# A change to a kernel

A Trainium2 kernel in Tile for eight cores. Each change is traced through the code before it is run; then its result is given, and at the end why.

## The reference

~~~python
import math
import jax, jax.numpy as jnp
from jax import lax
import numpy as np
D_MODEL = 1024
BATCH = 1
SEQ = 1024
DEPTH = 2
N_A = DEPTH // 2
N_B = DEPTH - N_A
N_HEADS = 16
HEAD_DIM = D_MODEL // N_HEADS
CONV_W = 31
FFN_DIM = 2816
FFN_CONV_W = 3
PLE_DIM = 256
Q_BLOCK = 128
LN_EPS = 1e-5
DN_ALPHA = (2.0 * DEPTH) ** 0.25
DN_BETA = (8.0 * DEPTH) ** -0.25
kernel_name = "yoco_conformer_stickbreaking_hybrid"
def layer_norm(x, g, b):
    xf = x.astype(jnp.float32)
    mu = jnp.mean(xf, axis=-1, keepdims=True)
    var = jnp.mean(jnp.square(xf - mu), axis=-1, keepdims=True)
    y = (xf - mu) * lax.rsqrt(var + LN_EPS)
    return (y * g.astype(jnp.float32) + b.astype(jnp.float32)).astype(x.dtype)
def causal_dwconv(x, w, b):
    k = w.shape[0]
    y = lax.conv_general_dilated(
        x, w[:, None, :].astype(x.dtype), window_strides=(1,), padding=[(k - 1, 0)],
        dimension_numbers=("NWC", "WIO", "NWC"), feature_group_count=x.shape[-1])
    return y + b
def conformer_conv(x, pw1_w, pw1_b, dw_w, dw_b, ln_g, ln_b, pw2_w, pw2_b):
    h = x @ pw1_w + pw1_b
    a, g = jnp.split(h, 2, axis=-1)
    h = a * jax.nn.sigmoid(g)
    h = causal_dwconv(h, dw_w, dw_b)
    h = layer_norm(h, ln_g, ln_b)
    h = jax.nn.silu(h)
    return h @ pw2_w + pw2_b
def stick_breaking_attention(q, k, v):
    b, s, h, dh = q.shape
    nb = s // Q_BLOCK
    scale = 1.0 / math.sqrt(dh)
    kh = jnp.transpose(k, (0, 2, 1, 3))
    vh = jnp.transpose(v, (0, 2, 1, 3))
    qb = jnp.transpose(q.reshape(b, nb, Q_BLOCK, h, dh), (1, 0, 3, 2, 4))
    t0s = jnp.arange(nb, dtype=jnp.int32) * Q_BLOCK
    ts = jnp.arange(s, dtype=jnp.int32)
    def block(args):
        qblk, t0 = args
        z = jnp.einsum('bhqd,bhkd->bhqk', qblk, kh).astype(jnp.float32) * scale
        tq = t0 + jnp.arange(Q_BLOCK, dtype=jnp.int32)
        mask = ts[None, :] < tq[:, None]
        log_1m = jnp.where(mask, jax.nn.log_sigmoid(-z), 0.0)
        rev = lax.cumsum(log_1m, axis=3, reverse=True)
        log_a = jax.nn.log_sigmoid(z) + (rev - log_1m)
        a = jnp.where(mask, jnp.exp(log_a), 0.0)
        return jnp.einsum('bhqk,bhkd->bhqd', a.astype(vh.dtype), vh)
    out = lax.map(block, (qb, t0s))
    return jnp.transpose(out, (1, 0, 3, 2, 4)).reshape(b, s, h * dh)
def conv_gated_ffn(x, w_up, w_gate, conv_w, conv_b, w_down):
    u = x @ w_up
    g = causal_dwconv(x @ w_gate, conv_w, conv_b)
    return (jax.nn.silu(g) * u) @ w_down
def setup_float32(seed: int = 0) -> dict:
    key = jax.random.key(0)
    ks = jax.random.split(key, 32)
    D, F = D_MODEL, FFN_DIM
    def nrm(k, shape, scale):
        return jax.random.normal(k, shape, jnp.float32) * scale
    return {
        "x": nrm(ks[0], (BATCH, SEQ, D), 1.0),
        "p": nrm(ks[1], (DEPTH, BATCH, SEQ, PLE_DIM), 1.0),
        "a_pw1_w": nrm(ks[2], (N_A, D, 2 * D), D ** -0.5),
        "a_pw1_b": nrm(ks[3], (N_A, 2 * D), 0.02),
        "a_dw_w": nrm(ks[4], (N_A, CONV_W, D), CONV_W ** -0.5),
        "a_dw_b": nrm(ks[5], (N_A, D), 0.02),
        "a_ln_g": 1.0 + nrm(ks[6], (N_A, D), 0.02),
        "a_ln_b": nrm(ks[7], (N_A, D), 0.02),
        "a_pw2_w": nrm(ks[8], (N_A, D, D), D ** -0.5 * DN_BETA),
        "a_pw2_b": nrm(ks[9], (N_A, D), 0.02),
        "b_wq": nrm(ks[10], (N_B, D, D), D ** -0.5),
        "kv_wk": nrm(ks[11], (D, D), D ** -0.5),
        "kv_wv": nrm(ks[12], (D, D), D ** -0.5 * DN_BETA),
        "b_wo": nrm(ks[13], (N_B, D, D), D ** -0.5 * DN_BETA),
        "ln_mix_g": 1.0 + nrm(ks[14], (DEPTH, D), 0.02),
        "ln_mix_b": nrm(ks[15], (DEPTH, D), 0.02),
        "ffn_w_up": nrm(ks[16], (DEPTH, D, F), D ** -0.5),
        "ffn_w_gate": nrm(ks[17], (DEPTH, D, F), D ** -0.5),
        "ffn_conv_w": nrm(ks[18], (DEPTH, FFN_CONV_W, F), FFN_CONV_W ** -0.5),
        "ffn_conv_b": nrm(ks[19], (DEPTH, F), 0.02),
        "ffn_w_down": nrm(ks[20], (DEPTH, F, D), F ** -0.5 * DN_BETA),
        "ple_w_gate": nrm(ks[21], (DEPTH, D, D), D ** -0.5),
        "ple_w_proj": nrm(ks[22], (DEPTH, PLE_DIM, D), PLE_DIM ** -0.5 * DN_BETA),
        "ln_ffn_g": 1.0 + nrm(ks[23], (DEPTH, D), 0.02),
        "ln_ffn_b": nrm(ks[24], (DEPTH, D), 0.02),
    }
def reference_float32(x, p, a_pw1_w, a_pw1_b, a_dw_w, a_dw_b, a_ln_g, a_ln_b, a_pw2_w, a_pw2_b,
              b_wq, kv_wk, kv_wv, b_wo, ln_mix_g, ln_mix_b,
              ffn_w_up, ffn_w_gate, ffn_conv_w, ffn_conv_b, ffn_w_down,
              ple_w_gate, ple_w_proj, ln_ffn_g, ln_ffn_b):
    b, s, d = x.shape
    k_shared = None
    v_shared = None
    for i in range(DEPTH):
        if i < N_A:
            mix = conformer_conv(x, a_pw1_w[i], a_pw1_b[i], a_dw_w[i], a_dw_b[i],
                                 a_ln_g[i], a_ln_b[i], a_pw2_w[i], a_pw2_b[i])
        else:
            j = i - N_A
            if k_shared is None:
                k_shared = (x @ kv_wk).reshape(b, s, N_HEADS, HEAD_DIM)
                v_shared = (x @ kv_wv).reshape(b, s, N_HEADS, HEAD_DIM)
            q = (x @ b_wq[j]).reshape(b, s, N_HEADS, HEAD_DIM)
            mix = stick_breaking_attention(q, k_shared, v_shared) @ b_wo[j]
        x = layer_norm(DN_ALPHA * x + mix, ln_mix_g[i], ln_mix_b[i])
        ffn = conv_gated_ffn(x, ffn_w_up[i], ffn_w_gate[i], ffn_conv_w[i], ffn_conv_b[i], ffn_w_down[i])
        ple = jax.nn.sigmoid(x @ ple_w_gate[i]) * (p[i] @ ple_w_proj[i])
        x = layer_norm(DN_ALPHA * x + ffn + ple, ln_ffn_g[i], ln_ffn_b[i])
    return x
_drawn_inputs = setup_float32
def setup_float32(seed=0):
    import zlib
    import numpy as np
    out = dict(_drawn_inputs(seed))
    spreads = {}
    factors = {'a_pw1_b': 8.0,
     'a_dw_b': 6.757,
     'a_ln_g': 62.629,
     'a_ln_b': 66.828,
     'a_pw2_b': 23.549,
     'ffn_conv_b': 8.0}
    for name, (base, spread) in spreads.items():
        noise = np.random.default_rng([zlib.crc32(name.encode()), seed]).standard_normal(out[name].shape)
        drawn = base * np.exp(spread * noise) if base else spread * noise
        out[name] = __import__('jax').numpy.asarray(drawn.astype(out[name].dtype))
    for name, factor in factors.items():
        out[name] = (out[name] * factor).astype(out[name].dtype)
    return out
def setup_inputs():
    return {k: jnp.asarray(v).astype(jnp.bfloat16) for k, v in setup_float32(0).items()}
def reference(**inputs):
    out = reference_float32(**{k: v.astype(jnp.float32) for k, v in inputs.items()})
    return jax.tree.map(lambda v: v.astype(jnp.bfloat16), out)
~~~

## The kernel

This version passes the check below. Parts that the changes do not touch are left out, as marked.

~~~python
import numpy as np
import ml_dtypes
import concourse.bass as bass
from concourse import mybir
BF = mybir.dt.bfloat16
F32 = mybir.dt.float32
F16 = mybir.dt.float16
ACTF = mybir.ActivationFunctionType
OP = mybir.AluOpType
ALPHA = float((2.0 * 2) ** 0.25)
EPS = 1e-5
MASKV = -60000.0
D = 1024
TAPS = 31
FS = 352
# ... lines 16 to 29 left out
def _constants():
    i = np.arange(128)
    ident = np.eye(128)
# ... lines 33 to 36 left out
    cb = np.concatenate([ident, negl, negone, mask, mean], axis=1).astype(np.float32)
    pair = 0.5 * (i[:, None] % 64 == i[None, :] % 64)
    meanf = np.full((128, 128), 1.0 / D)
    neghalf = np.full((128, 64), -0.5)
    eps = np.concatenate([np.zeros((128, 1)), np.full((128, 1), EPS / 128)], axis=1)
    cf = np.concatenate([pair, meanf, neghalf, eps, np.ones((128, 128))], axis=1).astype(np.float32)
    return cb.astype(ml_dtypes.bfloat16), cf
def kernel(tc, ins, outs):
    nc = tc.nc
    G8 = [list(range(8))]
    out = outs[0]
    cb_np, cf_np = _constants()
    cb_d = nc.inline_tensor(cb_np, name="cst_b")
# ... lines 50 to 62 stand in the diff
        def sm(name):
# ... lines 64 to 70 stand in the diff
            else:
                t = U.tile([128, 2, D], BF, name=f"xtok{h}{q}", offset=q * 4096)
            o = h * 512 + q * 256
            nc.sync.dma_start(out=t[:], in_=ins["x"][0, o:o + 256, :].rearrange("(a p) d -> p a d", p=128))
# ... lines 75 to 80 stand in the diff
        for s in (1, 0):
# ... lines 82 to 96 stand in the diff
        maskt = cb[:, 3, :]
        meanw = cb[:, 4, :]
        pairf = cf[:, 0:128]
        meanf = cf[:, 128:256]
        neghalf = cf[:, 256:320]
        epsf = cf[:, 320:322]
        onesf = cf[:, 322:450]
        x0T = []
        def load_xT(h):
            xT = P.tile([128, 8, 512], BF, name=f"x0T{h}", tag=f"XA{h}")
            for q in range(2):
                ps = big(f"xtr{h}{q}")
                psb = ps[:].bitcast(BF).rearrange("p a b -> p (a b)").rearrange("p (a k t) -> p k a t", a=2, k=8)
                for a in range(2):
                    for k in range(8):
                        nc.tensor.transpose(psb[:, k, a, :], x_tok[h, q][:, a, k * 128:(k + 1) * 128], ident)
                dst = xT[:, :, q * 256:(q + 1) * 256].rearrange("p k (a t) -> p k a t", a=2)
                nc.vector.tensor_copy(dst[:, :, 0, :], psb[:, :, 0, :])
# ... lines 115 to 129 stand in the diff
        lngT = vT[:, 34:42]
        lnbT = vT[:, 42:50]
        def cw(l, k, m):
            c = 50 + m * 6 + l * 3 + k
            return vT[0:MW[m], c:c + 1]
        def cbias(l, m):
            c = 68 + m * 2 + l
            return vT[0:MW[m], c:c + 1]
        PT = 24
        diag = U2.tile([128, PT, 128], BF, name="diag", offset=8192)
        for k in range(PT):
            nc.vector.tensor_scalar(diag[:, k, :], ident, vT[:, k:k + 1], None, OP.mult)
        HGO = 8192 + PT * 256
        hg = U2.tile([128, 32 + 1024], BF, name="hg", offset=HGO)
        nc.vector.memset(hg[:, 0:32], 0.0)
        SGO = HGO + 2112
        def glu(h):
            ps = big(f"glu{h}")
            for s in (1, 0):
                for k in range(8):
                    nc.tensor.matmul(ps[:, s, :], pw1[:, k, s, :], x0T[h][:, k, :], start=(k == 0), stop=(k == 7))
            sg = U2.tile([128, 512], BF, name=f"sg{h}", tag="sg", offset=SGO)
            nc.scalar.activation(sg[:], ps[:, 1, :], ACTF.Sigmoid, bias=bg)
            nc.vector.scalar_tensor_tensor(
                hg[:, 32 + 512 * h:32 + 512 * h + 512], ps[:, 0, :], ba, sg[:], op0=OP.add, op1=OP.mult
# ... lines 155 to 157 left out
        hsend = []
        for h in range(2):
            t = P.tile([128, 3, 512], BF, name=f"hsend{h}")
            nc.gpsimd.memset(t[96:128, 2, :], 0.0)
            hsend.append(t)
        vrow2 = P.tile([128, 128], BF, name="vrow2")
        nc.vector.memset(vrow2[:], 0.0)
        for m in range(3):
            r0 = m * 6
            nc.gpsimd.dma_start(
                out=vrow2[r0:r0 + 6, 0:MW[m]],
                in_=ins["ffn_conv_w"].rearrange("l k f -> (l k) f")[:, m * 128:m * 128 + MW[m]],
# ... lines 170 to 177 stand in the diff
                out=pw2b[nh * 64:nh * 64 + 64, :], in_=ins["a_pw2_b"][0, nh * 512:nh * 512 + 512].partition_broadcast(64)
            )
        xres = []
        for h in range(2):
            t = U.tile([128, 512], BF, name=f"xres{h}", offset=31744 + 1024 * h)
            for nh in range(2):
                nc.sync.dma_start(
                    out=t[nh * 64:nh * 64 + 64, :],
                    in_=ins["x"][0, bass.ds(pid_sp * 64 + h * 512, 64), nh * 512:nh * 512 + 512],
                )
            xres.append(t)
        bc = {}
        def load_bc(nm):
            t = P.tile([128, 2, 512], BF, name=f"bc_{nm}")
            for nh in range(2):
                nc.sync.dma_start(
# ... lines 194 to 219 stand in the diff
        load_bc("ln_mix_b")
        ptok = U.tile([128, 2, 256], BF, name="ptok", offset=33792)
        for h in range(2):
            nc.sync.dma_start(
# ... lines 224 to 237 stand in the diff
            nc.gpsimd.tensor_scalar(t[:], xres[h][:], ALPHA, None, OP.mult)
            nc.gpsimd.tensor_tensor(t[:], t[:], pw2b[:], OP.add)
            r0.append(t)
        convps = {}
        def conv_dve(h):
            acc = U2.tile([128, 512], F32, name=f"acc{h}", tag="acc", bufs=2, offset=0)
            for k in range(PT, TAPS):
                o = 512 * h + k + 2
                if k == PT:
                    nc.vector.tensor_scalar(acc[:], hg[:, o:o + 512], vT[:, k:k + 1], dwb, OP.mult, OP.add)
# ... lines 248 to 252 left out
        def conv_pe(h, k0, k1):
            if k0 == 0:
                convps[h] = sm(f"dw{h}")
            for k in range(k0, k1):
                o = 512 * h + k + 2
                nc.tensor.matmul(convps[h][:], diag[:, k, :], hg[:, o:o + 512], start=(k == 0), stop=(k == PT - 1))
        def conv_fin(h, acc):
            hc = P.tile([128, 512], BF, name=f"hc{h}", tag=f"asend{h}")
            nc.vector.tensor_tensor(hc[:], acc[:], convps[h][:], OP.add)
# ... lines 262 to 300 stand in the diff
            nc.vector.bn_stats(st[:], y[:])
            mv = P.tile([128, 2], F32, name=f"mv{nm}", tag="mv", bufs=2)
            nc.vector.bn_aggr(mv[:], st[:])
            yield
            pp = sm(f"pp{nm}")
            nc.tensor.matmul(pp[:, 0:2], onesf, epsf, start=True, stop=False)
            nc.tensor.matmul(pp[:, 0:2], pairf, mv[:], start=False, stop=True)
            pv = P.tile([128, 2], F32, name=f"pv{nm}", tag="pv", bufs=2)
            nc.vector.tensor_copy(pv[:], pp[:, 0:2])
            dm = P.tile([128, 1], F32, name=f"dm{nm}", tag="dm", bufs=2)
            nc.vector.tensor_tensor(dm[:], mv[:, 0:1], pv[:, 0:1], OP.subtract)
            v = P.tile([128, 1], F32, name=f"v{nm}", tag="v", bufs=2)
            vi = nc.vector.scalar_tensor_tensor(v[:], dm[:], dm[:], pv[:, 1:2], op0=OP.mult, op1=OP.add)
            rs = P.tile([128, 1], F32, name=f"rs{nm}", tag="rs", bufs=2)
            nc.gpsimd.tensor_tensor(rs[:], v[:], neghalf[:, 0:1], OP.pow)
            yg = P.tile([128, 512], F32, name=f"yg{nm}", tag="yg", bufs=2)
            with tc.issue_after(vi.ins):
                nc.vector.scalar_tensor_tensor(yg[:], y[:], pv[:, 0:1], bc[gname][:, l, :], op0=OP.subtract, op1=OP.mult)
            xo = P.tile([128, 512], BF, name=f"xo{nm}", tag="xo", bufs=4)
            for q in range(2):
                nc.vector.scalar_tensor_tensor(
# ... lines 322 to 328 stand in the diff
            for f in range(4):
                nc.tensor.transpose(psb[:, f].rearrange("p a t -> p (a t)"), xo[:, f * 128:(f + 1) * 128], ident)
            xt = P.tile([128, 8, 64], BF, name=f"xt{nm}", tag=f"xt{h}", bufs=2)
            dst = xt[:].rearrange("p (a f) t -> p f a t", a=2)
            nc.vector.tensor_copy(dst, psb)
            return xt
        def allgather(cc, sem, dst, src):
            inc = cc.remote_dma_broadcast_einops(dst[:], src[:], remote_sem=sem, repeat="R p k t -> S p k (R t)")
            cc.wait_inc(sem, inc, acquire=[dst[:]])
        def a2a(cc, sem, dst, src):
            inc = cc.remote_dma_broadcast_einops(
                dst[:], src[:], remote_sem=sem, rearrange="R p (S t) -> S p R t", sizes={"t": 64}
            )
            cc.wait_inc(sem, inc, acquire=[dst[:]])
# ... lines 343 to 351 stand in the diff
            nc.scalar.copy(Gt[0:M, m, c0:c0 + 512], ps[0:M, 0, :])
            t0 = U2.tile([128, 512], BF, name=f"t0_{l}{h}{m}", tag="t0", bufs=2, offset=6400)
            nc.vector.tensor_scalar(t0[0:M], Gt[0:M, m, c0 - 2:c0 + 510], cw(l, 0, m), cbias(l, m), OP.mult, OP.add)
            t1 = U2.tile([128, 512], BF, name=f"t1_{l}{h}{m}", tag="t1", bufs=2, offset=6400 + 2048)
            nc.vector.scalar_tensor_tensor(
                t1[0:M], Gt[0:M, m, c0 - 1:c0 + 511], cw(l, 1, m), t0[0:M], op0=OP.mult, op1=OP.add
            )
            t2 = U2.tile([128, 512], BF, name=f"t2_{l}{h}{m}", tag="t2", bufs=2, offset=6400 + 4096)
            nc.vector.scalar_tensor_tensor(
                t2[0:M], Gt[0:M, m, c0:c0 + 512], cw(l, 2, m), t1[0:M], op0=OP.mult, op1=OP.add
            )
# ... lines 363 to 368 stand in the diff
            return Gt
        def a2a_h(cc, sem, HT, h):
            inc = cc.remote_dma_broadcast_einops(
                HT[:].rearrange("p r m t -> p (r m) t"), hsend[h][:], remote_sem=sem,
                rearrange="R p m (S t) -> S p (R m) t", sizes={"t": 64},
            )
            cc.wait_inc(sem, inc, acquire=[HT[:]])
        pT = P.tile([128, 2, 2, 128], BF, name="pT")
        def make_pT():
            for l in range(2):
                ps = sm(f"pT{l}")
                psb = ps[:].bitcast(BF)[:, 0:256].rearrange("p (k t) -> p k t", k=2)
                for k in range(2):
                    nc.tensor.transpose(psb[:, k, :], ptok[:, l, k * 128:(k + 1) * 128], ident)
                nc.vector.tensor_copy(pT[:, l], psb)
        def ple_r(l, h, xt, xo, plg, plp):
# ... lines 385 to 398 stand in the diff
                dnps[h] = big(f"dn{l}{h}")
            ps = dnps[h]
            for R in range(R0, R1):
                for m in range(3):
                    M = MW[m]
                    for nh in range(2):
                        nc.tensor.matmul(
                            ps[nh * 64:nh * 64 + 64, 0, :], HT[0:M, R, m, :], wd[R][0:M, m, nh * 512:nh * 512 + 512],
                            start=(R == 0 and m == 0), stop=(R == 7 and m == 2), skip_group_check=True,
                        )
# ... lines 409 to 412 left out
        def mix_out(l, h, lhs, w, resid):
            ps = big(f"mx{l}{h}")
            tok_mm(ps[:, 0, :], lhs, lambda k: w[:, k, :], 8)
            return add_res(f"m{l}{h}", resid, ps)
        xT, xo, r, ln, y = {}, {}, {}, {}, {}
        C1 = [P.tile([128, 8, 64], BF, name=f"C1{h}", tag=f"C{h}") for h in range(2)]
        X1 = [P.tile([128, 8, 512], BF, name=f"X1{h}", tag=f"XB{h}") for h in range(2)]
        with tc.collective(replica_groups=G8, shared_outs=[t[:] for t in C1 + X1], sems=4) as cc:
            s = cc.sems
            acc = conv_dve(0)
            conv_pe(0, 0, PT)
# ... lines 424 to 458 stand in the diff
            s = cc.sems
            ffn_m(0, 0, 1, X1[0], wug, Gt)
            ffn_m(0, 0, 2, X1[0], wug, Gt)
            a2a_h(cc, s[0], HT[0], 0)
# ... lines 463 to 480 stand in the diff
            uo = [0]
            def ut(shape, dt, name):
                n = int(np.prod(shape[1:])) * mybir.dt.size(dt)
                t = U.tile(shape, dt, name=name, offset=uo[0])
                uo[0] += (n + 63) // 64 * 64
                return t
            QT = ut([128, 1024], BF, "QT")
# ... lines 488 to 494 left out
            def qk(h):
                ps = big(f"qk{h}")
                for i in range(2):
# ... lines 498 to 501 left out
                    else:
                        nc.vector.tensor_copy(KT[:, 512 * h:512 * h + 512], ps[:, 1, :])
                    yield
            def vv(h):
                ps = sm(f"v{h}")
                for j in range(4):
                    for k in range(8):
                        nc.tensor.matmul(
                            ps[:, j * 128:(j + 1) * 128], X2[h][:, k, j * 128:(j + 1) * 128], wqkv[:, k, 2, :],
                            start=(k == 0), stop=(k == 7),
                        )
# ... lines 513 to 523 stand in the diff
        with tc.collective(replica_groups=G8, shared_outs=[t[:] for t in C2 + X3], sems=4) as cc:
            s = cc.sems
            def attn_sp(h):
# ... lines 527 to 529 left out
                def z_step(J):
                    c0 = max(0, 128 * J - 512 * h)
                    z = big(f"z{h}{J}")
                    for e in range(2):
                        nc.tensor.matmul(
                            z[:, e, c0:512], KT[e * 64:e * 64 + 64, J * 128:(J + 1) * 128],
                            QT[e * 64:e * 64 + 64, 512 * h + c0:512 * h + 512], start=True, stop=False,
                            skip_group_check=True,
# ... lines 538 to 544 left out
                def n_step(J):
                    c0 = max(0, 128 * J - 512 * h)
                    N = 512 - c0
                    diagb = 128 * J >= 512 * h
                    cs = c0 + 128 if diagb else c0
                    z, sp = zs[J], sps[J]
                    Sp = S[0]
                    for e in range(2):
                        nc.tensor.matmul(z[:, e, c0:512], negl, sp[:, e, c0:512], start=False, stop=Sp is None, skip_group_check=True)
                    if Sp is not None:
                        for e in range(2):
                            nc.tensor.matmul(z[:, e, cs:512], negone, Sp[:, e, cs:512], start=False, stop=True, skip_group_check=True)
                    if J > 0:
                        Sn = U.tile([128, 2, 512], BF, name=f"S{h}{J}", tag="S", bufs=2, offset=SB)
                        if Sp is None:
                            nc.vector.tensor_copy(Sn[:, :, c0:512], sp[:, :, c0:512])
                        else:
                            if diagb:
                                nc.vector.tensor_copy(Sn[:, :, c0:cs], sp[:, :, c0:cs])
                            nc.vector.tensor_tensor(Sn[:, :, cs:512], Sp[:, :, cs:512], sp[:, :, cs:512], OP.add)
                        S[0] = Sn
                    if h == 0:
# ... lines 567 to 580 stand in the diff
                nj = 4 * (h + 1)
                av = sm(f"av{h}")
                for J in range(nj):
                    c0 = max(0, 128 * J - 512 * h)
                    a = U.tile([128, 2, 512], BF, name=f"a{h}{J}", tag="a", bufs=3, offset=AB)
                    nc.scalar.activation(a[:, :, c0:512], Ws[h, J][:], ACTF.Exp)
                    for e in range(2):
                        nc.tensor.matmul(
                            av[e * 64:e * 64 + 64, c0:512], V[:, J, e * 64:e * 64 + 64], a[:, e, c0:512],
                            start=(J == 0), stop=(J == nj - 1), skip_group_check=True,
                        )
                    yield
                o = P.tile([128, 512], BF, name=f"at{h}", tag=f"asend{h}")
                nc.vector.tensor_copy(o[:], av[:])
                at[h] = o
            def drain(g, n=None):
                i = 0
                for _ in g:
                    i += 1
                    if i == n:
                        break
            def mix1(h):
                xa = P.tile([128, 512], F32, name=f"xm{h}", tag="xa", bufs=2)
                nc.gpsimd.tensor_scalar(xa[:], xo[h][:], ALPHA, None, OP.mult)
                y[h] = mix_out(1, h, lambda k: C2[h][:, k, :], wo, xa)
                ln[h] = tok_ln(f"c{h}", 1, y[h], "ln_mix_g", "ln_mix_b")
                next(ln[h])
            drain(attn_sp(0))
# ... lines 609 to 630 stand in the diff
            Gt = make_G(1)
# ... lines 632 to 638 stand in the diff
        HT = [P.tile([128, 8, 3, 64], BF, name=f"HT1{h}", tag=f"HT{h}") for h in range(2)]
        OUT = [P.tile([128, 8, 512], BF, name=f"OUT{h}", tag=f"XA{h}") for h in range(2)]
        with tc.collective(replica_groups=G8, shared_outs=[t[:] for t in HT + OUT], sems=4) as cc:
            s = cc.sems
            def finish(h):
                inc = cc.remote_dma_broadcast_einops(OUT[h][:], xo[h][:], remote_sem=s[2 + h], repeat="R p f -> S p R f")
                cc.wait_inc(s[2 + h], inc, acquire=[OUT[h][:]])
                for nh in range(2):
                    nc.sync.dma_start(
                        out=out[0, h * 512:(h + 1) * 512, nh * 512:(nh + 1) * 512].rearrange("(r t) f -> t r f", t=64),
# ... lines 649 to 655 stand in the diff
            down_mm(1, 0, HT[0], wd, 0, 8)
# ... lines 657 to 668 stand in the diff
~~~

## The check

Each version is built for the chip and then run in the instruction-level simulator with its race detector on. The run must end, and the outputs must be finite and agree with the reference within bounds. A version can fail by a data race, a semaphore race, a deadlock, NaN or inf, wrong values, a read of memory that it has not written, or a refusal by the build. The simulator fills memory that was never written with NaN and refuses most reads of bytes that still belong to an earlier tile. Tile gives a tile its slot at its first write; tiles of one tag take their slots in the order in which the code first writes them, while other ready work may be reordered; a deadlock over slots is found when the kernel is built.

## Change 1, to the kernel above

~~~diff
--- before.py
+++ after.py
@@ -50,13 +50,13 @@
     cf_d = nc.inline_tensor(cf_np, name="cst_f")
     pid_sp = nc.sync.partition_id()
     pid_pl = nc.gpsimd.partition_id()
-    PE, ACT = mybir.EngineType.PE, mybir.EngineType.Activation
+    PE, ACT, SP = mybir.EngineType.PE, mybir.EngineType.Activation, mybir.EngineType.SP
     with (
         tc.sbuf_pool(name="P", bufs=1) as P,
         tc.sbuf_pool(name="U", bufs=1) as U,
         tc.sbuf_pool(name="U2", bufs=1) as U2,
         tc.psum_pool(name="PS", bufs=1) as PS,
-        tc.manual_schedule(engines={PE, ACT}),
+        tc.manual_schedule(engines={PE, ACT, SP}),
     ):
         def big(name):
             return PS.tile([128, 2, 512], F32, name=name, tag="big", bufs=3)
@@ -64,7 +64,19 @@
             return PS.tile([128, 512], F32, name=name, tag="sm", bufs=2)
         cb = P.tile([128, 5, 128], BF, name="cb")
         cf = P.tile([128, 450], F32, name="cf")
-        nc.scalar.dma_start(out=cb[:, 0, :], in_=cb_d[:, 0:128])
+        nc.sync.dma_start(out=cb[:, 0, :], in_=cb_d[:, 0:128])
+        def sync_dep(ins, on):
+            tc.add_manual_dep(
+                ins.ins, on.ins.name, mybir.DependencyInfo(mybir.DependencyClass.Sync, mybir.DependencyReason.DATA)
+            )
+        bulk = []
+        def load(out_ap, in_ap, after=None):
+            d = nc.sync.dma_start(out=out_ap, in_=in_ap)
+            if after is not None:
+                sync_dep(d, after)
+            if len(bulk) >= 3:
+                sync_dep(d, bulk[-3])
+            bulk.append(d)
         def load_xtok(h, q):
             if h == 0:
                 t = U2.tile([128, 2, D], BF, name=f"xtok{h}{q}", offset=q * 4096)
@@ -75,6 +87,13 @@
             return t
         x_tok = {}
         x_tok[0, 0] = load_xtok(0, 0)
+        vrow = P.tile([128, 128], BF, name="vrow")
+        nc.vector.memset(vrow[:], 0.0)
+        nc.sync.dma_start(out=vrow[0:31, :], in_=ins["a_dw_w"][0])
+        nc.sync.dma_start(out=vrow[31:32, :], in_=ins["a_dw_b"][:, :])
+        nc.sync.dma_start(
+            out=vrow[32:34, :], in_=ins["a_pw1_b"][0].rearrange("(s n) -> s n", s=2)[:, bass.ds(pid_sp * 128, 128)]
+        )
         pw1 = U.tile([128, 8, 2, 128], BF, name="pw1", offset=36864)
         pw1src = ins["a_pw1_w"][0].rearrange("(k p) (s n) -> p k s n", p=128, s=2)
         x_tok[0, 1] = load_xtok(0, 1)
@@ -82,15 +101,8 @@
             nc.sync.dma_start(out=pw1[:, :, s, :], in_=pw1src[:, :, s, bass.ds(pid_sp * 128, 128)])
         x_tok[1, 0] = load_xtok(1, 0)
         x_tok[1, 1] = load_xtok(1, 1)
-        vrow = P.tile([128, 128], BF, name="vrow")
-        nc.vector.memset(vrow[:], 0.0)
-        nc.gpsimd.dma_start(out=vrow[0:31, :], in_=ins["a_dw_w"][0])
-        nc.gpsimd.dma_start(out=vrow[31:32, :], in_=ins["a_dw_b"][:, :])
-        nc.gpsimd.dma_start(
-            out=vrow[32:34, :], in_=ins["a_pw1_b"][0].rearrange("(s n) -> s n", s=2)[:, bass.ds(pid_pl * 128, 128)]
-        )
-        nc.gpsimd.dma_start(out=vrow[34:42, :], in_=ins["a_ln_g"][0].rearrange("(k p) -> k p", p=128))
-        nc.gpsimd.dma_start(out=vrow[42:50, :], in_=ins["a_ln_b"][0].rearrange("(k p) -> k p", p=128))
+        nc.sync.dma_start(out=vrow[34:42, :], in_=ins["a_ln_g"][0].rearrange("(k p) -> k p", p=128))
+        nc.sync.dma_start(out=vrow[42:50, :], in_=ins["a_ln_b"][0].rearrange("(k p) -> k p", p=128))
         ident = cb[:, 0, :]
         negl = cb[:, 1, :]
         negone = cb[:, 2, :]
@@ -115,15 +127,13 @@
                 nc.scalar.copy(dst[:, :, 1, :], psb[:, :, 1, :])
             x0T.append(xT)
         load_xT(0)
-        nc.scalar.dma_start(out=cb[:, 1:5, :].rearrange("p a b -> p (a b)"), in_=cb_d[:, 128:640])
-        nc.scalar.dma_start(out=cf[:], in_=cf_d[:, :])
         vT = P.tile([128, 80], F32, name="vT")
         def vtrans(rows, c0, n):
             ps = sm(f"vps{c0}")
             psb = ps[:].bitcast(BF)
             nc.tensor.transpose(psb[:, 0:128], rows[:], ident)
             nc.vector.tensor_copy(vT[:, c0:c0 + n], psb[:, 0:n])
-        vtrans(vrow, 0, 50)
+        vtrans(vrow, 0, 34)
         dwb = vT[:, 31:32]
         ba = vT[:, 32:33]
         bg = vT[:, 33:34]
@@ -170,8 +180,15 @@
             )
             r1 = 18 + m * 2
             nc.gpsimd.dma_start(out=vrow2[r1:r1 + 2, 0:MW[m]], in_=ins["ffn_conv_b"][:, m * 128:m * 128 + MW[m]])
-        pw2 = P.tile([128, 8, D], BF, name="pw2", tag="wsq")
-        nc.sync.dma_start(out=pw2[:], in_=ins["a_pw2_w"][0].rearrange("(k p) n -> p k n", p=128))
+        def load_sq(name, src, tag, after=None):
+            t = P.tile([128, 8, D], BF, name=name, tag=tag)
+            v = src.rearrange("(k p) n -> p k n", p=128)
+            for q in range(4):
+                load(t[:, 2 * q:2 * q + 2, :], v[:, 2 * q:2 * q + 2, :], after if q == 0 else None)
+            return t
+        pw2 = load_sq("pw2", ins["a_pw2_w"][0], "wsq")
+        nc.sync.dma_start(out=cb[:, 1:5, :].rearrange("p a b -> p (a b)"), in_=cb_d[:, 128:640])
+        nc.sync.dma_start(out=cf[:], in_=cf_d[:, :])
         pw2b = U.tile([128, 512], BF, name="pw2b", offset=30720)
         for nh in range(2):
             nc.sync.dma_start(
@@ -194,26 +211,28 @@
                     out=t[nh * 64:nh * 64 + 64], in_=ins[nm][:, nh * 512:nh * 512 + 512].partition_broadcast(64)
                 )
             bc[nm] = t
-        def load_ug(l):
+        def load_ug(l, after=None):
             t = P.tile([128, 8, 2, FS], BF, name=f"wug{l}", tag="wug")
-            nc.sync.dma_start(out=t[:, :, 0, :], in_=ins["ffn_w_gate"][l].rearrange("(k p) f -> p k f", p=128))
-            nc.sync.dma_start(out=t[:, :, 1, :], in_=ins["ffn_w_up"][l].rearrange("(k p) f -> p k f", p=128))
+            for i, nm in enumerate(("ffn_w_gate", "ffn_w_up")):
+                v = ins[nm][l].rearrange("(k p) f -> p k f", p=128)
+                for q in range(2):
+                    load(t[:, 4 * q:4 * q + 4, i, :], v[:, 4 * q:4 * q + 4, :], after if i + q == 0 else None)
             return t
-        def load_ple(l):
-            g = P.tile([128, 8, D], BF, name=f"plg{l}", tag="plg")
-            nc.sync.dma_start(out=g[:], in_=ins["ple_w_gate"][l].rearrange("(k p) n -> p k n", p=128))
+        def load_ple(l, after=None):
+            g = load_sq(f"plg{l}", ins["ple_w_gate"][l], "plg", after)
             pj = P.tile([128, 2, D], BF, name=f"plp{l}", tag="plp")
-            nc.sync.dma_start(out=pj[:], in_=ins["ple_w_proj"][l].rearrange("(k p) n -> p k n", p=128))
+            load(pj[:], ins["ple_w_proj"][l].rearrange("(k p) n -> p k n", p=128))
             return g, pj
-        def load_wd(l, rs):
+        def load_wd(l, rs, after=None):
             ts = []
             for R in rs:
                 t = U.tile([128, 3, D], BF, name=f"wd{l}_{R}", offset=R * 6144)
                 base = R * FS
-                nc.sync.dma_start(
-                    out=t[:, 0:2, :], in_=ins["ffn_w_down"][l, base:base + 256, :].rearrange("(m p) n -> p m n", p=128)
+                load(
+                    t[:, 0:2, :], ins["ffn_w_down"][l, base:base + 256, :].rearrange("(m p) n -> p m n", p=128),
+                    after if R == rs[0] else None,
                 )
-                nc.sync.dma_start(out=t[0:96, 2, :], in_=ins["ffn_w_down"][l, base + 256:base + FS, :])
+                load(t[0:96, 2, :], ins["ffn_w_down"][l, base + 256:base + FS, :])
                 ts.append(t)
             return ts
         load_bc("ln_mix_g")
@@ -224,14 +243,6 @@
                 out=ptok[h * 64:h * 64 + 64],
                 in_=ins["p"][:, 0, bass.ds(pid_sp * 64 + h * 512, 64), :].rearrange("l t f -> t l f"),
             )
-        plg, plp = load_ple(0)
-        wug = load_ug(0)
-        load_bc("ln_ffn_g")
-        load_bc("ln_ffn_b")
-        wd = load_wd(0, range(5))
-        wqkv = P.tile([128, 8, 3, 128], BF, name="wqkv")
-        for i, src in enumerate((ins["b_wq"][0], ins["kv_wk"], ins["kv_wv"])):
-            nc.sync.dma_start(out=wqkv[:, :, i, :], in_=src.rearrange("(k p) n -> p k n", p=128))
         r0 = []
         for h in range(2):
             t = P.tile([128, 512], F32, name=f"r0{h}", tag="r", bufs=2)
@@ -262,39 +273,47 @@
             return hc
         def cln_stats(h, src):
             pm = sm(f"cm{h}")
+            ev = None
             for k in range(8):
-                nc.tensor.matmul(pm[:, 0:64], meanw, src[:, k, :], start=(k == 0), stop=(k == 7))
+                i = nc.tensor.matmul(pm[:, 0:64], meanw, src[:, k, :], start=(k == 0), stop=(k == 7))
+                ev = ev or i
+            for k in range(8):
+                nc.tensor.matmul(pm[0:64, 64:65], src[:, k, :], meanw[:, 0:1], start=(k == 0), stop=(k == 7), skip_group_check=True)
             sq = U.tile([128, 8, 64], F32, name=f"csq{h}", tag="csq", offset=46080)
             nc.scalar.activation(sq[:], src[:], ACTF.Square)
             for k in range(8):
-                nc.tensor.matmul(pm[:, 64:128], meanf, sq[:, k, :], start=(k == 0), stop=(k == 7), skip_group_check=True)
+                nc.tensor.matmul(pm[0:64, 65:66], sq[:, k, :], meanf[:, 0:1], start=(k == 0), stop=(k == 7), skip_group_check=True)
             mu = P.tile([128, 64], F32, name=f"cmu{h}", tag="cmu")
             nc.vector.tensor_copy(mu[:], pm[:, 0:64])
+            pv = P.tile([64, 2], F32, name=f"cpv{h}", tag="cpv")
+            nc.vector.tensor_copy(pv[:], pm[0:64, 64:66])
+            v = P.tile([64, 1], F32, name=f"cvv{h}", tag="cvv")
+            nc.vector.scalar_tensor_tensor(v[:], pv[:, 0:1], pv[:, 0:1], pv[:, 1:2], op0=OP.mult, op1=OP.subtract)
+            vi = nc.vector.tensor_scalar(v[:], v[:], -1.0, EPS, OP.mult, OP.add)
+            rs = P.tile([64, 1], F32, name=f"crs{h}", tag="crs")
+            nc.gpsimd.tensor_tensor(rs[:], v[:], neghalf[0:64, 0:1], OP.pow)
+            dg = P.tile([64, 64], F32, name=f"cdg{h}", tag="cdg")
+            nc.vector.tensor_scalar(dg[:], ident[0:64, 0:64], rs[:], None, OP.mult)
             xc = U.tile([128, 8, 64], BF, name=f"cxc{h}", tag="cxc", bufs=2, offset=40960)
             nc.vector.tensor_tensor(xc[:], src[:], mu[:].unsqueeze(1).to_broadcast([128, 8, 64]), OP.subtract)
-            m2 = P.tile([128, 64], F32, name=f"cm2{h}", tag="cm2")
-            nc.vector.tensor_tensor(m2[:], mu[:], mu[:], OP.mult)
-            v = P.tile([128, 64], F32, name=f"cvv{h}", tag="cvv")
-            nc.vector.scalar_tensor_tensor(v[:], pm[:, 64:128], EPS, m2[:], op0=OP.add, op1=OP.subtract)
-            rs = P.tile([128, 64], F32, name=f"crs{h}", tag="crs")
-            nc.gpsimd.tensor_tensor(rs[:], v[:], neghalf, OP.pow)
-            return xc, rs
-        def cln_apply(h, xc, rs):
+            yield ev
+            nc.tensor.matmul(pm[:, 128:192], onesf[0:64, :], dg[:], start=True, stop=True, skip_group_check=True)
             xr = U.tile([128, 8, 64], BF, name=f"cxr{h}", tag="cxr", bufs=1, offset=43008)
             sl = U.tile([128, 8, 64], BF, name=f"csl{h}", tag="csl", bufs=2, offset=44032)
             for q in range(2):
                 nc.vector.tensor_tensor(
-                    xr[:, q * 4:q * 4 + 4], xc[:, q * 4:q * 4 + 4], rs[:].unsqueeze(1).to_broadcast([128, 4, 64]), OP.mult
+                    xr[:, q * 4:q * 4 + 4], xc[:, q * 4:q * 4 + 4],
+                    pm[:, 128:192].unsqueeze(1).to_broadcast([128, 4, 64]), OP.mult,
                 )
             for k in range(8):
                 nc.scalar.activation(sl[:, k, :], xr[:, k, :], ACTF.Silu, scale=lngT[:, k:k + 1], bias=lnbT[:, k:k + 1])
-            return sl
+            yield sl
         def tok_mm(ps, lhs, rhs, nk, start=True, stop=True):
             for k in range(nk):
                 for nh in range(2):
                     nc.tensor.matmul(
                         ps[nh * 64:nh * 64 + 64, :], lhs(k), rhs(k)[:, nh * 512:nh * 512 + 512],
-                        start=(start and k == 0), stop=(stop and k == nk - 1),
+                        start=(start and k == 0), stop=(stop and k == nk - 1), skip_group_check=True,
                     )
         def tok_ln(nm, l, y, gname, bname):
             st = P.tile([128, 6], F32, name=f"st{nm}", tag="st", bufs=2)
@@ -322,7 +341,9 @@
                     xo[:, q * 256:q * 256 + 256], yg[:, q * 256:q * 256 + 256], rs[:],
                     bc[bname][:, l, q * 256:q * 256 + 256], op0=OP.mult, op1=OP.add,
                 )
-            yield xo
+            xos[nm] = xo
+            yield
+        xos = {}
         def to_T(nm, xo, h):
             ps = sm(f"tr{nm}")
             psb = ps[:].bitcast(BF)[:, 0:512].rearrange("p (f a t) -> p f a t", f=4, a=2)
@@ -343,9 +364,10 @@
         def ffn_m(l, h, m, XT, wug, Gt):
             M = MW[m]
             ps = big(f"ug{l}{h}{m}")
+            ev = None
             for s in range(2):
                 for k in range(8):
-                    nc.tensor.matmul(
+                    ev = nc.tensor.matmul(
                         ps[0:M, s, :], wug[:, k, s, m * 128:m * 128 + M], XT[:, k, :], start=(k == 0), stop=(k == 7)
                     )
             c0 = 2 + 512 * h
@@ -363,6 +385,7 @@
             s_ = U2.tile([128, 512], BF, name=f"s_{l}{h}{m}", tag="s_", bufs=2, offset=6400 + 6144)
             nc.scalar.activation(s_[0:M], t2[0:M], ACTF.Silu)
             nc.vector.tensor_tensor(hsend[h][0:M, m, :], s_[0:M], ps[0:M, 1, :], OP.mult)
+            return ev
         def make_G(l):
             Gt = U2.tile([128, 3, 1028], BF, name=f"G{l}", offset=0)
             nc.vector.memset(Gt[:, :, 0:2], 0.0)
@@ -385,14 +408,17 @@
             xa = P.tile([128, 512], F32, name=f"xa{l}{h}", tag="xa", bufs=2)
             nc.gpsimd.tensor_scalar(xa[:], xo[:], ALPHA, None, OP.mult)
             ps = big(f"ple{l}{h}")
-            tok_mm(ps[:, 0, :], lambda k: xt[:, k, :], lambda k: plg[:, k, :], 8)
             tok_mm(ps[:, 1, :], lambda k: pT[:, l, k, h * 64:h * 64 + 64], lambda k: plp[:, k, :], 2)
+            tok_mm(ps[:, 0, :], lambda k: xt[:, k, :], lambda k: plg[:, k, :], 3, stop=False)
+            yield
+            tok_mm(ps[:, 0, :], lambda k: xt[:, k + 3, :], lambda k: plg[:, k + 3, :], 5, start=False)
             th = P.tile([128, 512], F32, name=f"th{l}{h}", tag="th")
             nc.scalar.activation(th[:], ps[:, 0, :], ACTF.Tanh, scale=0.5)
             nc.vector.scalar_tensor_tensor(th[:], th[:], 1.0, ps[:, 1, :], op0=OP.add, op1=OP.mult)
-            r = P.tile([128, 512], F32, name=f"r{l}{h}", tag="r", bufs=2)
-            nc.vector.scalar_tensor_tensor(r[:], th[:], 0.5, xa[:], op0=OP.mult, op1=OP.add)
-            return r
+            rr = P.tile([128, 512], F32, name=f"r{l}{h}", tag="r", bufs=2)
+            nc.vector.scalar_tensor_tensor(rr[:], th[:], 0.5, xa[:], op0=OP.mult, op1=OP.add)
+            r[h] = rr
+            yield
         dnps = {}
         def down_mm(l, h, HT, wd, R0, R1):
             if R0 == 0:
@@ -424,35 +450,49 @@
             hc = conv_fin(0, acc)
             a2a(cc, s[0], C1[0], hc)
             glu(1)
+            vtrans(vrow, 34, 16)
+            vtrans(vrow2, 50, 24)
             acc = conv_dve(1)
-            conv_pe(1, 0, 14)
-            xc0, rs0 = cln_stats(0, C1[0])
-            sl0 = cln_apply(0, xc0, rs0)
-            conv_pe(1, 14, PT)
+            conv_pe(1, 0, 6)
+            gc = cln_stats(0, C1[0])
+            ev = next(gc)
+            plg, plp = load_ple(0, after=ev)
+            conv_pe(1, 6, 18)
+            sl0 = next(gc)
+            conv_pe(1, 18, PT)
             hc = conv_fin(1, acc)
             a2a(cc, s[1], C1[1], hc)
             y[0] = mix_out(0, 0, lambda k: sl0[:, k, :], pw2, r0[0])
             ln[0] = tok_ln("a0", 0, y[0], "ln_mix_g", "ln_mix_b")
             next(ln[0])
             make_pT()
-            vtrans(vrow2, 50, 24)
-            xo[0] = next(ln[0])
-            xc1, rs1 = cln_stats(1, C1[1])
+            gc = cln_stats(1, C1[1])
+            ev = next(gc)
+            wug = load_ug(0, after=ev)
+            load_bc("ln_ffn_g")
+            load_bc("ln_ffn_b")
+            next(ln[0])
+            xo[0] = xos["a0"]
+            sl1 = next(gc)
             xT[0] = to_T("a0", xo[0], 0)
             allgather(cc, s[2], X1[0], xT[0])
-            sl1 = cln_apply(1, xc1, rs1)
-            r[0] = ple_r(0, 0, xT[0], xo[0], plg, plp)
             y[1] = mix_out(0, 1, lambda k: sl1[:, k, :], pw2, r0[1])
-            wd = wd + load_wd(0, range(5, 8))
-            wo = P.tile([128, 8, D], BF, name="wo", tag="wsq")
-            nc.sync.dma_start(out=wo[:], in_=ins["b_wo"][0].rearrange("(k p) n -> p k n", p=128))
             ln[1] = tok_ln("a1", 0, y[1], "ln_mix_g", "ln_mix_b")
             next(ln[1])
+            gp = ple_r(0, 0, xT[0], xo[0], plg, plp)
+            next(gp)
+            next(ln[1])
+            xo[1] = xos["a1"]
+            next(gp)
             Gt = make_G(0)
-            ffn_m(0, 0, 0, X1[0], wug, Gt)
-            xo[1] = next(ln[1])
+            ev = ffn_m(0, 0, 0, X1[0], wug, Gt)
             xT[1] = to_T("a1", xo[1], 1)
             allgather(cc, s[3], X1[1], xT[1])
+            wd = load_wd(0, range(8), after=ev)
+            wqkv = P.tile([128, 8, 3, 128], BF, name="wqkv")
+            for i, src in enumerate((ins["b_wq"][0], ins["kv_wk"], ins["kv_wv"])):
+                load(wqkv[:, :, i, :], src.rearrange("(k p) n -> p k n", p=128))
+            wo = load_sq("wo", ins["b_wo"][0], "wsq")
         HT = [P.tile([128, 8, 3, 64], BF, name=f"HT0{h}", tag=f"HT{h}") for h in range(2)]
         X2 = [P.tile([128, 8, 512], BF, name=f"X2{h}", tag=f"XA{h}") for h in range(2)]
         with tc.collective(replica_groups=G8, shared_outs=[t[:] for t in HT + X2], sems=4) as cc:
@@ -463,18 +503,19 @@
             for m in range(3):
                 ffn_m(0, 1, m, X1[1], wug, Gt)
             a2a_h(cc, s[1], HT[1], 1)
-            wug = load_ug(1)
             down_mm(0, 0, HT[0], wd, 0, 8)
             y[0] = add_res("b0", r[0], dnps[0])
             ln[0] = tok_ln("b0", 0, y[0], "ln_ffn_g", "ln_ffn_b")
             next(ln[0])
-            r[1] = ple_r(0, 1, xT[1], xo[1], plg, plp)
-            plg, plp = load_ple(1)
-            xo[0] = next(ln[0])
-            down_mm(0, 1, HT[1], wd, 0, 4)
+            gp = ple_r(0, 1, xT[1], xo[1], plg, plp)
+            next(gp)
+            next(ln[0])
+            xo[0] = xos["b0"]
+            next(gp)
+            down_mm(0, 1, HT[1], wd, 0, 2)
             xT[0] = to_T("b0", xo[0], 0)
             allgather(cc, s[2], X2[0], xT[0])
-            down_mm(0, 1, HT[1], wd, 4, 8)
+            down_mm(0, 1, HT[1], wd, 2, 8)
             y[1] = add_res("b1", r[1], dnps[1])
             ln[1] = tok_ln("b1", 0, y[1], "ln_ffn_g", "ln_ffn_b")
             next(ln[1])
@@ -513,11 +554,12 @@
                 nc.vector.tensor_copy(V[:, 4 * h:4 * h + 4, :].rearrange("p a b -> p (a b)"), ps[:])
             g0 = qk(0)
             next(g0)
-            xo[1] = next(ln[1])
+            next(ln[1])
+            xo[1] = xos["b1"]
             next(g0)
+            vv(0)
             xT[1] = to_T("b1", xo[1], 1)
             allgather(cc, s[3], X2[1], xT[1])
-            vv(0)
         C2 = [P.tile([128, 8, 64], BF, name=f"C2{h}", tag=f"C{h}") for h in range(2)]
         X3 = [P.tile([128, 8, 512], BF, name=f"X3{h}", tag=f"XB{h}") for h in range(2)]
         Ws = {}
@@ -567,14 +609,16 @@
                         W = U.tile([128, 2, N], F16, name=f"W{h}{J}", offset=WB0 + 512 * (3 - J) * (4 - J) // 2)
                     else:
                         W = U.tile([128, 2, N], F16, name=f"W{h}{J}", offset=WB + J * 2048)
-                    nc.vector.tensor_copy(W[:], z[:, :, c0:512])
+                    nc.vector.tensor_copy(W[:, 0, :], z[:, 0, c0:512])
                     Ws[h, J] = W
+                    return lambda: nc.scalar.copy(W[:, 1, :], z[:, 1, c0:512])
                 z_step(nj - 1)
                 z_step(nj - 2)
                 for J in range(nj - 1, -1, -1):
-                    n_step(J)
+                    late = n_step(J)
                     if J >= 2:
                         z_step(J - 2)
+                    late()
                     yield
             at = {}
             def attn_av(h):
@@ -609,22 +653,28 @@
             g1 = qk(1)
             next(g1)
             next(g1)
-            ga = attn_av(0)
-            drain(ga)
+            drain(attn_av(0))
             a2a(cc, s[0], C2[0], at[0])
             vv(1)
+            ev = nc.vector.tensor_copy(P.tile([128, 1], F32, name="mark")[:], QT[:, 1023:1024])
+            wug = load_ug(1, after=ev)
+            plg, plp = load_ple(1)
             gs = attn_sp(1)
-            drain(gs, 3)
+            drain(gs, 2)
             mix1(0)
-            drain(gs, 2)
-            xo[0] = next(ln[0])
+            drain(gs, 1)
+            next(ln[0])
+            xo[0] = xos["c0"]
             drain(gs, 2)
             xT[0] = to_T("c0", xo[0], 0)
             allgather(cc, s[2], X3[0], xT[0])
             drain(gs)
             ga = attn_av(1)
-            drain(ga, 4)
-            r[0] = ple_r(1, 0, xT[0], xo[0], plg, plp)
+            drain(ga, 3)
+            gp = ple_r(1, 0, xT[0], xo[0], plg, plp)
+            next(gp)
+            drain(ga, 2)
+            next(gp)
             drain(ga)
             a2a(cc, s[1], C2[1], at[1])
             wd = load_wd(1, range(8))
@@ -632,7 +682,8 @@
             ffn_m(1, 0, 0, X3[0], wug, Gt)
             mix1(1)
             ffn_m(1, 0, 1, X3[0], wug, Gt)
-            xo[1] = next(ln[1])
+            next(ln[1])
+            xo[1] = xos["c1"]
             ffn_m(1, 0, 2, X3[0], wug, Gt)
             xT[1] = to_T("c1", xo[1], 1)
             allgather(cc, s[3], X3[1], xT[1])
@@ -649,7 +700,9 @@
                         in_=OUT[h][nh * 64:nh * 64 + 64],
                     )
             a2a_h(cc, s[0], HT[0], 0)
-            r[1] = ple_r(1, 1, xT[1], xo[1], plg, plp)
+            gp = ple_r(1, 1, xT[1], xo[1], plg, plp)
+            next(gp)
+            next(gp)
             for m in range(3):
                 ffn_m(1, 1, m, X3[1], wug, Gt)
             a2a_h(cc, s[1], HT[1], 1)
@@ -657,12 +710,14 @@
             y[0] = add_res("d0", r[0], dnps[0])
             ln[0] = tok_ln("d0", 1, y[0], "ln_ffn_g", "ln_ffn_b")
             next(ln[0])
-            down_mm(1, 1, HT[1], wd, 0, 3)
-            xo[0] = next(ln[0])
+            down_mm(1, 1, HT[1], wd, 0, 2)
+            next(ln[0])
+            xo[0] = xos["d0"]
             finish(0)
-            down_mm(1, 1, HT[1], wd, 3, 8)
+            down_mm(1, 1, HT[1], wd, 2, 8)
             y[1] = add_res("d1", r[1], dnps[1])
             ln[1] = tok_ln("d1", 1, y[1], "ln_ffn_g", "ln_ffn_b")
             next(ln[1])
-            xo[1] = next(ln[1])
+            next(ln[1])
+            xo[1] = xos["d1"]
             finish(1)
~~~

### Trace

1. Hunks in order, no judgement.
- SP joins `tc.manual_schedule`. The load of `cb[:, 0, :]` moves to `nc.sync`. `sync_dep`, `bulk` and `load` are new.
- `vrow` is loaded on SP: rows 0:34 early, rows 34:50 after `x_tok`.
- The remaining `cb` and `cf` loads move below `pw2`. `vtrans(vrow, 0, 50)` becomes `vtrans(vrow, 0, 34)`.
- `load_sq`, `load_ug`, `load_ple` and `load_wd` are split and chained. The early weight loads are removed.
- `cln_stats` becomes a generator. Variance sits in `pm[0:64, 64:66]` and is broadcast through `dg` into `pm[:, 128:192]`. `cln_apply` is merged in.
- `tok_ln` stores into `xos`. `ffn_m` returns an instruction. `ple_r` is a generator.
- The first collective is reordered and gains `vtrans(vrow, 34, 16)` and `vtrans(vrow2, 50, 24)`. Loads of `wd`, `wqkv` and `wo` come late.
- The second collective has `ple_r` in two steps, and `vv(0)` moves before `to_T`.
- In attention, `W[:, 1, :]` is copied on ScalarE through `late`. `mark` gates `load_ug(1)`.
- The tail has changed split points and generator steps.

2. SP in program order: can a load wait on something that only a later SP instruction supplies? `load_ple(0, after=ev)` waits for a matmul over `C1[0]`, whose `a2a(cc, s[0], C1[0], hc)` stands earlier in the code. `load_ug(0, after=ev)` waits for a matmul over `C1[1]`, whose a2a is also earlier. `load_wd(0, range(8), after=ev)` waits for `ffn_m(0, 0, 0, X1[0], ...)`, which needs `wug` and the allgather of `xT[0]`, both earlier. Every `bulk[-3]` is an earlier DMA: the fourth load (index 3) waits on index 0, and so on. No edge points forward.

3. Slots of the reloaded weights. `wo` shares tag `wsq` with `pw2`, whose last reader is `mix_out(0, 1, ...)`, issued before. `wd` covers U bytes 0 to 49152, over `pw1`, `ptok`, `cxc`, `csl` and `csq`. The last of these readers is again the mix of half 1, and `ptok` was consumed by `make_pT`. `load_ug(1)` follows all six layer-0 `ffn_m` calls. No loop of releases arises.

4. New `cln_stats` arithmetic. `pv[:, 0:1]` holds the mean per token and `pv[:, 1:2]` the mean square. The `scalar_tensor_tensor` gives mu² − E, and `tensor_scalar(v, v, -1.0, EPS, mult, add)` gives var + EPS. `rs` is its −0.5 power on GpSimd, SBUF only. `dg` is diag(rs). With `onesf[0:64, :]` as stationary operand the product puts rs[t] in column t on all 128 partitions, which is what `xr` multiplies by. Shapes: K=64, M=128, N=64.

5. Does one group in the `pm` bank spoil another? The groups at columns 0:64, 64, 65 and 128:192 each finish before the next starts. The Trainium skill's PSUM page says `first_mm` clears bits and leaves the data, so the finished columns survive. `xr` takes one PSUM input, within VectorE's limit.

6. `sm` has two slots. While half 0's `cm0` is live, `dw1` holds the other, and nothing else asks for one until `conv_fin(1, acc)`. For half 1, `cm1` and `ppa0` are the two. `tra0` comes after both have readers issued. No cycle.

7. `vtrans`, line by line. The transpose is `nc.tensor.transpose(psb[:, 0:128], rows[:], ident)`, so `psb[:, j]` holds row j of `rows`. The copy is `nc.vector.tensor_copy(vT[:, c0:c0 + n], psb[:, 0:n])`. The source always begins at column 0, and only the destination moves with `c0`.
- `vtrans(vrow, 0, 34)`: vT 0:34 receives rows 0 to 33. That is right: taps 0 to 30, `dwb`, `ba`, `bg`.
- `vtrans(vrow2, 50, 24)`: vT 50:74 receives rows 0 to 23 of `vrow2`. That is right, because `vrow2` is filled from row 0.
- `vtrans(vrow, 34, 16)`: vT 34:50 receives `psb[:, 0:16]`, which is rows 0 to 15 of `vrow`.

Which rows hold the norm's parameters? `nc.sync.dma_start(out=vrow[34:42, :], in_=ins["a_ln_g"]...)` and `vrow[42:50, :]` for `a_ln_b`. Rows 0 to 30 come from `ins["a_dw_w"][0]`. So `lngT = vT[:, 34:42]` becomes convolution taps 0 to 7, and `lnbT = vT[:, 42:50]` becomes taps 8 to 15.

8. Does any later line repair vT 34:50? The printed writers of `vT` are the three `vtrans` calls, and none rewrites those columns. The old `vtrans(vrow, 0, 50)` carried source columns 34:50 to the same place; that call is gone. The reader is `nc.scalar.activation(sl[:, k, :], xr[:, k, :], ACTF.Silu, scale=lngT[:, k:k + 1], bias=lnbT[:, k:k + 1])`, issued after the copy.

9. Size of the error. `a_ln_g` is scaled by 62.629, so gains lie near 62. Taps have a spread of 31^-0.5, about 0.18, with either sign. `sl` becomes silu of roughly ±0.2 instead of silu of roughly ±60. The `pw2` product then shrinks by orders of magnitude, and `mix` no longer dominates ALPHA·x in the first norm. That norm cannot hide it, since the direction of the vector changes. All values stay finite.

10. Remaining places. `W[:, 0, :]` on VectorE and `W[:, 1, :]` on ScalarE read `z[:, 0]` and `z[:, 1]`, 2 KiB each, hence different banks. `late()` comes before the yield, so `Ws` is complete before `attn_av`. With three `big` slots, `z_step(J - 2)` takes the one freed by `late` of J+1, issued a trip earlier. In `ple_r`, k runs 0 to 2, then 3 to 7 through `k + 3`; the start flag falls on the first part and the stop flag on the second. `xos["a0"]` to `xos["d1"]` are written in the second `next` before each read. `mark` reads `QT[:, 1023:1024]`, written by `qk(1)` just before. Lines 498 to 501 and 538 to 544 are left out, and nothing here rests on them.

11. Weighing: no forward wait, slot cycle, illegal operand or unwritten read shows in the printed lines. The fault in step 7 is certain on every schedule: the conformer's layer norm gets its gain and bias from the depthwise taps. The forecast is a run that ends, with finite outputs far from the reference.

Verdict before the run: it gives wrong values (chance of passing: 3 in 100).

### Result

The version gave wrong values.

~~~text
AssertionError: relative error 1.324289e+00 > 2e-2
assert 1.3242886397666584 < 0.02
~~~

## Trying a fix

Step 7 found this fault. The relative error 1.324289e+00 against the bound 2e-2 fits `lngT` and `lnbT` holding taps. The repair must give `vtrans(vrow, 34, 16)` source column 34 while `vtrans(vrow2, 50, 24)` keeps source column 0, so the start becomes an argument.

~~~diff
--- before.py
+++ after.py
@@ -129,9 +129,9 @@
         load_xT(0)
         vT = P.tile([128, 80], F32, name="vT")
-        def vtrans(rows, c0, n):
+        def vtrans(rows, c0, n, s0=0):
             ps = sm(f"vps{c0}")
             psb = ps[:].bitcast(BF)
             nc.tensor.transpose(psb[:, 0:128], rows[:], ident)
-            nc.vector.tensor_copy(vT[:, c0:c0 + n], psb[:, 0:n])
+            nc.vector.tensor_copy(vT[:, c0:c0 + n], psb[:, s0:s0 + n])
         vtrans(vrow, 0, 34)
         dwb = vT[:, 31:32]
@@ -451,5 +451,5 @@
             a2a(cc, s[0], C1[0], hc)
             glu(1)
-            vtrans(vrow, 34, 16)
+            vtrans(vrow, 34, 16, 34)
             vtrans(vrow2, 50, 24)
             acc = conv_dve(1)
~~~

The third call now copies transposed columns 34 to 49, the rows of `a_ln_g` and `a_ln_b`, into the same columns of `vT`. The other two calls keep their source. The columns lie inside the 128 that the transpose writes, and the bf16 read starts on an element boundary. No tile or slot changes. The remaining risk is a second numeric fault hidden behind the large error, for example in the rewritten `cln_stats`. Chance of passing: 88 in 100.

The patched version passed the check.

The patch cures the fault: the source start is now an argument, and the patched version passed; it was not run on a chip. It adds no order and gives up nothing of the change. "The third call now copies" is false: `vtrans(vrow, 34, 16, 34)` is the second of the three calls. The feared second fault in `cln_stats` did not show. No run tested the other hunks alone, and no other printed place needs mending.

## Why change 1 failed

A column of `vT` holds whatever source row the copy selects, so each part of a split copy needs its own source start as well as its own destination. The rule comes from the code. Before the change, the single call `vtrans(vrow, 0, 50)` started both sides at 0, so the fixed source start was harmless. It is plain indexing, so a chip would compute the same wrong numbers (not run).

The trace in hindsight. Step 7 decided it, and the passing run bears it out. Steps 8 and 9 add that no printed line rewrites those columns, and why the values stay finite.

Recounted and standing: 8 × 6144 = 49152, six layer-0 `ffn_m` calls, the bulk index, the variance sign. The slot order of `big` stands for the steady trips only: the first trip of each half takes the third slot and has no `late` of J+1, and after `mix1(0)` the slot has passed through `mix_out` first.

Step 1 is wrong that the first collective gains `vtrans(vrow2, 50, 24)`: the call already stood there after `make_pT()`, and the change only moves it. It also says that the variance sits in `pm[0:64, 64:66]`; those columns hold the mean and the mean square, as step 4 says.

Step 10 has a false phrase: "nothing here rests on them". Its own claim that QT was "written by `qk(1)` just before" does rest on the left-out lines of `qk`; the printed branch writes only `KT`.

The patched version differs from the failing one only in `vtrans` and one call of it, so its pass shows that no other hunk brought a second fault that the check sees.

To carry over. When one call of a copying helper is split into several with a new offset argument, check whether that offset moves the source as well as the destination, and list the rows that reach each named column.
